# The on-engine transposes of the main expert loop now land in PSUM instead of an SBUF staging buffer, with their waits and readers adapted

A Trainium2 kernel in raw Bass, reviewed for correctness before it was run.

## The reference

~~~python
import math
import jax, jax.numpy as jnp
from jax import lax
import numpy as np
D_MODEL = 1024
BATCH = 1
SEQ = 256
DEPTH = 1
GRID_W = 64
WIN_H = 8
WIN_W = 16
NA_HEADS = 8
NA_HEAD_DIM = 64
NA_WIDTH = NA_HEADS * NA_HEAD_DIM
SG_GROUPS = 4
SG_GROUP_DIM = 128
SG_WIDTH = SG_GROUPS * SG_GROUP_DIM
SG_CHUNK = 128
IN_COLS = 3 * NA_WIDTH + 2 * SG_WIDTH + 2 * D_MODEL
PEER_HEADS = 8
PEER_N_KEYS = 128
PEER_N_EXPERTS = PEER_N_KEYS * PEER_N_KEYS
PEER_KEY_DIM = 256
PEER_HALF = PEER_KEY_DIM // 2
PEER_TOPK = 16
PEER_BLOCK = 128
DN_ALPHA = (2 * DEPTH) ** 0.25
DN_BETA = (8 * DEPTH) ** -0.25
LN_EPS = 1e-5
kernel_name = "hybrid_natten_sgu_peer_deepnorm"
def layer_norm(x, g, b):
    xf = x.astype(jnp.float32)
    mu = jnp.mean(xf, axis=-1, keepdims=True)
    xc = xf - mu
    var = jnp.mean(xc * xc, axis=-1, keepdims=True)
    y = xc * lax.rsqrt(var + LN_EPS)
    return (y * g.astype(jnp.float32) + b.astype(jnp.float32)).astype(x.dtype)
def neighbourhood_attention(q, k, v, rpb):
    b, s, h, dh = q.shape
    rows = s // GRID_W
    kh = min(WIN_H, rows)
    kw = WIN_W
    qg = q.reshape(b, rows, GRID_W, h, dh)
    kg = k.reshape(b, rows, GRID_W, h, dh)
    vg = v.reshape(b, rows, GRID_W, h, dh)
    cols = np.arange(GRID_W)
    col_start = np.clip(cols - kw // 2, 0, GRID_W - kw)
    col_idx = col_start[:, None] + np.arange(kw)[None, :]
    dc = col_idx - cols[:, None] + (WIN_W - 1)
    scale = dh ** -0.5
    def row_block(r):
        rs = jnp.clip(r - kh // 2, 0, rows - kh)
        q_r = lax.dynamic_index_in_dim(qg, r, axis=1, keepdims=False)
        k_r = lax.dynamic_slice_in_dim(kg, rs, kh, axis=1)[:, :, col_idx]
        v_r = lax.dynamic_slice_in_dim(vg, rs, kh, axis=1)[:, :, col_idx]
        dr = rs + jnp.arange(kh) - r + (WIN_H - 1)
        bias = rpb[:, dr[None, :, None], dc[:, None, :]]
        logits = jnp.einsum('bqhd,bkqwhd->bhqkw', q_r, k_r).astype(jnp.float32) * scale
        logits = logits + bias.astype(jnp.float32)[None]
        p = jax.nn.softmax(logits.reshape(b, h, GRID_W, kh * kw), axis=-1)
        p = p.reshape(b, h, GRID_W, kh, kw).astype(v.dtype)
        return jnp.einsum('bhqkw,bkqwhd->bqhd', p, v_r)
    out = lax.map(row_block, jnp.arange(rows))
    return out.transpose(1, 0, 2, 3, 4).reshape(b, s, h * dh)
def spatial_gating(u, v, norm_g, norm_b, w_s, b_s):
    b, s, _ = u.shape
    n = s // SG_CHUNK
    v = layer_norm(v, norm_g, norm_b)
    vc = v.reshape(b, n, SG_CHUNK, SG_GROUPS, SG_GROUP_DIM)
    mixed = jnp.einsum('gpq,bnqgc->bnpgc', w_s, vc) + b_s.T[None, None, :, :, None]
    return u * mixed.reshape(b, s, SG_WIDTH)
def peer_layer(x, wq, subkeys1, subkeys2, u_tab, v_tab):
    b, s, d = x.shape
    xb = x.reshape(b * s // PEER_BLOCK, PEER_BLOCK, d)
    def block(xt):
        q = (xt @ wq).reshape(PEER_BLOCK, PEER_HEADS, PEER_KEY_DIM)
        s1 = jnp.einsum('thd,nd->thn', q[..., :PEER_HALF], subkeys1).astype(jnp.float32)
        s2 = jnp.einsum('thd,nd->thn', q[..., PEER_HALF:], subkeys2).astype(jnp.float32)
        v1, i1 = lax.top_k(s1, PEER_TOPK)
        v2, i2 = lax.top_k(s2, PEER_TOPK)
        cand = (v1[..., :, None] + v2[..., None, :]).reshape(PEER_BLOCK, PEER_HEADS, PEER_TOPK * PEER_TOPK)
        vals, pos = lax.top_k(cand, PEER_TOPK)
        e1 = jnp.take_along_axis(i1, pos // PEER_TOPK, axis=-1)
        e2 = jnp.take_along_axis(i2, pos % PEER_TOPK, axis=-1)
        ids = e1 * PEER_N_KEYS + e2
        g = jax.nn.softmax(vals, axis=-1)
        a = jnp.einsum('td,thkd->thk', xt, u_tab[ids])
        hid = (jax.nn.gelu(a.astype(jnp.float32)) * g).astype(xt.dtype)
        return jnp.einsum('thk,thkd->td', hid, v_tab[ids])
    return lax.map(block, xb).reshape(b, s, d)
def setup_inputs(seed: int = 0) -> dict:
    key = jax.random.key(seed)
    ks = jax.random.split(key, 20)
    f32 = jnp.float32
    nrm = lambda k, shp, sc: jax.random.normal(k, shp, f32) * sc
    L = DEPTH
    return {
        "x": nrm(ks[0], (BATCH, SEQ, D_MODEL), 1.0),
        "w_in": nrm(ks[1], (L, D_MODEL, IN_COLS), D_MODEL ** -0.5),
        "na_rpb": nrm(ks[2], (L, NA_HEADS, 2 * WIN_H - 1, 2 * WIN_W - 1), 0.1),
        "sg_norm_g": 1.0 + nrm(ks[3], (L, SG_WIDTH), 0.02),
        "sg_norm_b": nrm(ks[4], (L, SG_WIDTH), 0.02),
        "sg_spatial_w": nrm(ks[5], (L, SG_GROUPS, SG_CHUNK, SG_CHUNK), SG_CHUNK ** -0.5),
        "sg_spatial_b": 1.0 + nrm(ks[6], (L, SG_GROUPS, SG_CHUNK), 0.02),
        "w_branch_na": nrm(ks[7], (L, NA_WIDTH, D_MODEL), NA_WIDTH ** -0.5),
        "w_branch_sg": nrm(ks[8], (L, SG_WIDTH, D_MODEL), SG_WIDTH ** -0.5),
        "w_out": nrm(ks[9], (L, D_MODEL, D_MODEL), DN_BETA * D_MODEL ** -0.5),
        "ln1_g": 1.0 + nrm(ks[10], (L, D_MODEL), 0.02),
        "ln1_b": nrm(ks[11], (L, D_MODEL), 0.02),
        "peer_wq": nrm(ks[12], (L, D_MODEL, PEER_HEADS * PEER_KEY_DIM), D_MODEL ** -0.5),
        "peer_subkeys1": nrm(ks[13], (L, PEER_N_KEYS, PEER_HALF), PEER_HALF ** -0.5),
        "peer_subkeys2": nrm(ks[14], (L, PEER_N_KEYS, PEER_HALF), PEER_HALF ** -0.5),
        "peer_u": nrm(ks[15], (L, PEER_N_EXPERTS, D_MODEL), D_MODEL ** -0.5),
        "peer_v": nrm(ks[16], (L, PEER_N_EXPERTS, D_MODEL), DN_BETA),
        "ln2_g": 1.0 + nrm(ks[17], (L, D_MODEL), 0.02),
        "ln2_b": nrm(ks[18], (L, D_MODEL), 0.02),
    }
def reference(x, w_in, na_rpb, sg_norm_g, sg_norm_b, sg_spatial_w, sg_spatial_b,
              w_branch_na, w_branch_sg, w_out, ln1_g, ln1_b, peer_wq, peer_subkeys1,
              peer_subkeys2, peer_u, peer_v, ln2_g, ln2_b):
    b, s, _ = x.shape
    splits = np.cumsum([NA_WIDTH, NA_WIDTH, NA_WIDTH, SG_WIDTH, SG_WIDTH, D_MODEL]).tolist()
    for l in range(DEPTH):
        proj = x @ w_in[l]
        q, k, v, su, sv, ga, gb = jnp.split(proj, splits, axis=-1)
        hd = (b, s, NA_HEADS, NA_HEAD_DIM)
        y_na = neighbourhood_attention(q.reshape(hd), k.reshape(hd), v.reshape(hd), na_rpb[l])
        y_sg = spatial_gating(jax.nn.gelu(su), jax.nn.gelu(sv), sg_norm_g[l], sg_norm_b[l],
                              sg_spatial_w[l], sg_spatial_b[l])
        merged = jax.nn.sigmoid(ga) * (y_na @ w_branch_na[l]) + jax.nn.sigmoid(gb) * (y_sg @ w_branch_sg[l])
        x = layer_norm(DN_ALPHA * x + merged @ w_out[l], ln1_g[l], ln1_b[l])
        y_peer = peer_layer(x, peer_wq[l], peer_subkeys1[l], peer_subkeys2[l], peer_u[l], peer_v[l])
        x = layer_norm(DN_ALPHA * x + y_peer, ln2_g[l], ln2_b[l])
    return x
_drawn_inputs = setup_inputs
def setup_inputs(seed=0):
    import zlib
    import numpy as np
    out = dict(_drawn_inputs(seed))
    spreads = {}
    factors = {'na_rpb': 2.869,
     'sg_norm_g': 3.716,
     'sg_norm_b': 3.712,
     'sg_spatial_b': 3.512,
     'ln2_g': 2.87,
     'ln2_b': 2.903}
    for name, (base, spread) in spreads.items():
        noise = np.random.default_rng([zlib.crc32(name.encode()), seed]).standard_normal(out[name].shape)
        drawn = base * np.exp(spread * noise) if base else spread * noise
        out[name] = __import__('jax').numpy.asarray(drawn.astype(out[name].dtype))
    for name, factor in factors.items():
        out[name] = (out[name] * factor).astype(out[name].dtype)
    return out
~~~

## The kernel before

This version passed the check below.

Parts that the change does not touch are left out, as marked.

~~~python
import math
import concourse.bass as bass
from concourse import mybir
F32 = mybir.dt.float32
F32R = mybir.dt.float32r
U32 = mybir.dt.uint32
ALU = mybir.AluOpType
ACT = mybir.ActivationFunctionType
AX_X = mybir.AxisListType.X
P = 128
D = 1024
T = 256
TB = T // P
KD = D // P
HEADS, DH = 8, 64
GRID_W, ROWS = 64, T // 64
WIN_H, WIN_W = 8, 16
RPB_W = 2 * WIN_W - 1
RPB_H = 2 * WIN_H - 1
W5 = 512
KW = W5 // P
GROUPS = 4
PH = 8
NK = 128
TOPK = 16
HALF = TOPK // 2
PAIRS = TOPK + (TOPK - 1) * HALF
SLOTS = PH * TOPK
ALPHA = 2.0 ** 0.25
EPS = 1e-5
LOWEST = -3.0e38
MASKED = -1.0e30
NB = NK
NPRE = 44
GROUP = 4
ROUNDS = (NB - NPRE) // GROUP
CYCLE = 3
CYCLES = ROUNDS // CYCLE
TURNS = (3, 3, 4)
TURNED = (0, 3, 7)
BODY = 4
AHEAD = 2
FILLS = 24
FILL_BLOCK = NB - FILLS
ZEROS = 512
STARTING = 15
NORMING = 30
ZERO_DMAS = 16
ZERO_AT = {c: 2 if c in (7, 9, 11, 13) else 1 for c in range(4, 16)}
CHUNKS = ["q", "k", "v", "sv", "su", "ga0", "ga1", "gb0", "gb1", "sg", "na", "o0", "o1", "w0", "w1", "w2", "w3"]
COL0 = {"q": 0, "k": W5, "v": 2 * W5, "su": 3 * W5, "sv": 4 * W5,
        "ga0": 5 * W5, "ga1": 6 * W5, "gb0": 7 * W5, "gb1": 8 * W5}
NHC = 2 * len(CHUNKS)
JOBS = []
# ... lines 55 to 59 left out
JOB = {n: j for j, (n, _) in enumerate(JOBS)}
JOB_OF_HC = {h: j for j, (_, hs) in enumerate(JOBS) for h in hs}
LAST_HC = {j: hs[-1] for j, (_, hs) in enumerate(JOBS)}
HC = {n: 2 * c for c, n in enumerate(CHUNKS)}
BIAS_HEADS = ((0, 2), (2, 5), (5, HEADS))
BIAS_RUN = (ROWS - 1) * RPB_W + GRID_W
# ... lines 66 to 68 left out
OUT_PARTS = [(0, 0, D), (1, 0, D // 2), (1, D // 2, D // 2)]
PICKS_AT = {HC["w1"]: [0, 1], HC["w1"] + 1: [2], HC["w2"] + 1: [3, 4], HC["w3"]: [5]}
ROUTE_AT = {HC["w2"]: 0, HC["w3"] + 1: 1}
PICKED = 6
BATCHES = ((0, 1, 0, 1), (1, 2, 0, 1), (0, 2, 1, 2), (0, 2, 2, 4), (0, 2, 4, 6), (0, 2, 6, 8))
EARLY = len(ROUTE_AT)
ORDER = [(0, 0, 0, 16), (1, 0, 0, 16), (0, 1, 0, 16), (1, 1, 0, 16), (0, 2, 0, 16), (1, 2, 0, 8), (0, 3, 0, 16),
         (1, 2, 8, 16), (0, 4, 0, 16), (1, 3, 0, 16), (0, 5, 0, 16), (1, 4, 0, 16), (0, 6, 0, 16), (1, 5, 0, 16),
         (0, 7, 0, 16), (1, 6, 0, 16), (1, 7, 0, 16)]
MOST_HEADS = 2
PICK_COST = (1.5, 1.5, 2.3)
def lookup_cost(heads):
    return 0.1 + 0.28 * heads
def route_cost(heads):
    return 14 * lookup_cost(heads)
def pick_costs(n):
    return sum(PICK_COST[m % 3] for m in range(PICKED, n))
def batch_costs(n):
    return pick_costs(6 * BATCHES[n - 1][3]) + sum(route_cost(b[3] - b[2]) for b in BATCHES[EARLY:n])
ALL_COST = batch_costs(len(BATCHES))
def splits_by(cost):
    return int((NPRE - 2) * cost / ALL_COST + 1e-6)
EXP_AFTER = [min(NPRE, 3 + splits_by(batch_costs(n) + pick_costs(6 * BATCHES[n][3]) - pick_costs(6 * BATCHES[n - 1][3])))
             for n in range(EARLY, len(BATCHES))]
Q = 32
NQ = P // Q
def free(ap, *dims, start=0):
    return bass.AP(ap.tensor, ap.offset + start, [list(ap.ap[0]), *[list(d) for d in dims]])
def hybrid_block(nc, x, w_in, na_rpb, sg_norm_g, sg_norm_b, sg_spatial_w, sg_spatial_b, w_branch_na,
                 w_branch_sg, w_out, ln1_g, ln1_b, peer_wq, peer_subkeys1, peer_subkeys2, peer_u,
# ... lines 99 to 101 left out
    def sb(name, shape, at, dt=F32):
        return nc.alloc_sbuf_tensor_at(name, shape, dt, offset=base + int(at))
    ident = sb("ident", [P, P], 0)
    iota = sb("iota", [P, P], 512)
    act_hi = sb("act_hi", [P, KD, T], 1 * K1, F32R)
    act_lo = sb("act_lo", [P, KD, T], 9 * K1, F32R)
    xres = sb("xres", [P, TB, D], 17 * K1)
    w_raw = sb("w_raw", [P, 2, 2 * KW * W5], 25 * K1)
# ... lines 110 to 122 left out
    bias_raw = sb("bias_raw", [P, HEADS, TB, BIAS_RUN], 185 * K1)
    mrg_hi = sb("mrg_hi", [P, KD, T], 121 * K1, F32R)
    mrg_lo = sb("mrg_lo", [P, KD, T], 129 * K1, F32R)
    prob = sb("prob", [P, 2, TB, T], 137 * K1)
    probT = sb("probT", [P, 2, TB, T], 141 * K1)
    yna_hi = sb("yna_hi", [P, KW, T], 145 * K1, F32R)
    yna_lo = sb("yna_lo", [P, KW, T], 149 * K1, F32R)
    ysgT_hi = sb("ysgT_hi", [P, KW, T], 153 * K1, F32R)
    ysgT_lo = sb("ysgT_lo", [P, KW, T], 157 * K1, F32R)
    gates = sb("gates", [P, 2 * KD, T], 161 * K1)
    ln1g = sb("ln1g", [P, D], 177 * K1)
    ln1b = sb("ln1b", [P, D], 181 * K1)
    x1T = sb("x1T", [P, KD, T], 129 * K1)
    sk_raw = sb("sk_raw", [P, 2, P], 203 * K1)
    skT = sb("skT", [P, 2, P], 204 * K1)
    pqT = sb("pqT", [P, 2, KW, T], 161 * K1)
    sc = sb("sc", [P, PH, TB, 2, NK], 89 * K1)
    topv = sb("topv", [P, TB, PH, 2, TOPK], 105 * K1)
    topi = sb("topi", [P, TB, PH, 2, TOPK], 107 * K1, U32)
    topf = sb("topf", [P, TB, PH, 2, TOPK], 109 * K1)
    cand = sb("cand", [P, 2, PAIRS], 111 * K1)
    cand2 = sb("cand2", [P, PAIRS], 113 * K1)
    past = sb("past", [P, TB, PH, TOPK], 128 * K1)
    sc2 = sb("sc2", [P, NK], 114 * K1)
    cv = sb("cv", [P, TB, PH, TOPK], 115 * K1)
    cpos = sb("cpos", [P, TB, PH, TOPK], 116 * K1, U32)
    chalf = sb("chalf", [P, 2, TB, PH, TOPK], 117 * K1, U32)
    chalff = sb("chalff", [P, 2, TB, PH, TOPK], 119 * K1)
    e1f = sb("e1f", [P, TB, SLOTS], 121 * K1)
    e2f = sb("e2f", [P, TB, SLOTS], 122 * K1)
    ids = sb("ids", [P, TB, SLOTS], 123 * K1)
    eq = sb("eq", [P, MOST_HEADS * TOPK, TOPK], 124 * K1)
    H = sb("H", [P, NK * T], 25 * K1)
    u_raw = sb("u_raw", [P, 4, D], 153 * K1)
    uT_hi = sb("uT_hi", [P, 4, KD, P], 169 * K1, F32R)
    uT_lo = sb("uT_lo", [P, 4, KD, P], 185 * K1, F32R)
    uT_raw = sb("uT_raw", [P, 4, KD, P], 185 * K1)
    cell = sb("cell", [P, TB, SLOTS], 201 * K1, U32)
    gw = sb("gw", [P, TB, SLOTS], 202 * K1)
    zeros = sb("zeros", [P, ZEROS], 205 * K1)
    v_raw = sb("v_raw", [P, 4, D], 153 * K1)
    v_hi = sb("v_hi", [P, BODY, D], 169 * K1, F32R)
    v_lo = sb("v_lo", [P, BODY, D], 185 * K1, F32R)
    g_in = sb("g_in", [P, BODY, T], 1 * K1)
    hid_hi = sb("hid_hi", [P, BODY, T], 5 * K1, F32R)
    hid_lo = sb("hid_lo", [P, BODY, T], 9 * K1, F32R)
    ln2g = sb("ln2g", [P, D], 25 * K1)
    ln2b = sb("ln2b", [P, D], 29 * K1)
    g_fill = sb("g_fill", [P, GROUP, P], 203 * K1)
    small = sb("small", [P, 104], 207 * K1)
    stats = small[:, 0:24]
    mv = small[:, 24:28]
    rstd = small[:, 28:30]
    rmax = small[:, 32:36]
    rsum = small[:, 36:40]
    rinv = small[:, 40:44]
    eps = small[:, 44:45]
    bsT = small[:, 48:52]
    gsum = small[:, 52:68]
    ginv = small[:, 68:84]
    column = small[:, 84:86]
    shift = small[:, 86:87]
    ln1gT = small[:, 88:96]
    ln1bT = small[:, 96:104]
    ps = nc.psum_tensor("ps", [P, 8, 512], F32).__enter__()
    weights = nc.dram_tensor("expert_weights", (NB * P, T), F32)
    table = weights.ap()
    table_cells = table.rearrange("e t -> (e t)").unsqueeze(1)
    def block_of(n):
        return NB - NPRE // 2 + n if n < NPRE // 2 else n - NPRE // 2
    def acc(j):
        return ps[:, 2 * (j % 2):2 * (j % 2) + 2, :].rearrange("p a b -> p (a b)")
    names = ["x_in0", "x_in1", "rpb_in0", "rpb_in1", "rpb_in2", "ws_in", "bs_in", "sgn_in", "ln1_in", "sk_in", "ln2_in",
             "w_first", "w_second", "w_hi_first", "w_lo_first", "w_in0", "w_in1", "w_hi_done", "w_lo_done", "w_used", "o1_first", "residual", "acc_free0", "acc_free1",
             "pool_done", "mask_done", "ident_ready", "tp_done", "tp_copied", "score_done", "logit_done",
             "max_done", "exp_done", "prob_ready", "probT_done", "probT_copied", "pv_done", "yna_hi_done",
             "yna_lo_done", "mix_done", "sgln_done", "ysg_done", "ysgT_done", "ysgT_hi_done",
             "ysgT_lo_done", "merged_sum", "mrg_hi_done", "mrg_lo_done", "ln_var", "ln_std", "shift_ready", "first_normed", "second_normed", "x1T_done", "scaled", "x1_ready", "ln1T_in",
             "act_hi_done", "act_lo_done", "pq_first", "pqT_first", "key_scores", "sc_copied", "soft_in", "soft_exp", "route_done",
             "zero_set", "zeroed", "scattered0", "scattered1", "g_in0", "g_in1", "g_in2", "g_in3",
             "g_fill_in0", "g_fill_in1", "g_fill_in2", "g_fill_in3", "fill_hid", "fill_done",
             "u_in0", "u_in1", "u_in2", "u_in3", "v_in0", "v_in1", "v_in2", "v_in3", "u_read", "u_turned", "uT_hi_done", "uT_lo_done", "v_hi_done",
             "v_lo_done", "a_done", "act_done", "hid_done", "hid_m", "hid_h", "y_first", "y_half", "y_done", "out_ready",
             "stored", "dve"]
    s = {n: nc.semaphore(n).__enter__() for n in names}
    class Chain:
        def __init__(self, eng, sem):
            self.eng, self.sem, self.n = eng, sem, 0
        def step(self, ins):
            ins.then_inc(self.sem, 1)
            self.n += 1
            return self.n
        def wait(self, n=None):
            self.eng.wait_ge(self.sem, self.n if n is None else n)
    u_dram = peer_u[0]
    v_dram = peer_v[0]
    def chunk_source(n):
        if n in COL0:
            return w_in[0, :, COL0[n]:COL0[n] + W5].rearrange("(p k) n -> p k n", p=P)
        if n in ("na", "sg"):
            w = w_branch_na if n == "na" else w_branch_sg
            return w[0].rearrange("(k p) n -> p k n", p=P)
        c = int(n[1]) * W5
        if n[0] == "w":
            return peer_wq[0, :, c:c + W5].rearrange("(p k) n -> p k n", p=P)
        return w_out[0, :, c:c + W5].rearrange("(k p) n -> p k n", p=P)
    def half_source(hc):
        c = hc // 2
        raw = w_raw[:, c % 2, :]
        if CHUNKS[c] in ("na", "sg"):
            return raw.rearrange("p (k n) -> p k n", k=KW)[:, :, (hc % 2) * W5:(hc % 2 + 1) * W5]
        return raw.rearrange("p (k n) -> p k n", k=KD)[:, (hc % 2) * KW:(hc % 2 + 1) * KW, :]
    blocks = nc.Block()
    block = blocks.__enter__()
    @block.sync
    def _(sp):
# ... lines 239 to 245 left out
        for c, n in enumerate(CHUNKS):
            if c >= 2:
                sp.wait_ge(s["w_lo_done"], 2 * (c - 1))
            dst = w_raw[:, c % 2, :].rearrange("p (k n) -> p k n", k=KW if n in ("na", "sg") else KD)
            if c == 0:
                sp.dma_start(dst[:, 0:KW // 2, :], chunk_source(n)[:, 0:KW // 2, :]).then_inc(s["w_first"], 16)
                for t in range(TB):
                    sp.dma_start(xres[:, t, :], x[0, t * P:(t + 1) * P, :]).then_inc(s[f"x_in{t}"], 16)
                sp.dma_start(dst[:, KW // 2:KW, :], chunk_source(n)[:, KW // 2:KW, :]).then_inc(s["w_second"], 16)
                sp.dma_start(dst[:, KW:KD, :], chunk_source(n)[:, KW:KD, :]).then_inc(s["w_in0"], 16)
            else:
                sp.dma_start(dst, chunk_source(n)).then_inc(s[f"w_in{c % 2}"], 16)
# ... lines 258 to 268 left out
            if c == 5:
                sp.dma_start(ln1g[:], ln1_g[0:1, :].broadcast_to([P, D])).then_inc(s["ln1_in"], 16)
                sp.dma_start(ln1b[:], ln1_b[0:1, :].broadcast_to([P, D])).then_inc(s["ln1_in"], 16)
                sp.dma_start(ln1gT, ln1_g[0].rearrange("(p k) -> p k", k=KD)).then_inc(s["ln1T_in"], 16)
                sp.dma_start(ln1bT, ln1_b[0].rearrange("(p k) -> p k", k=KD)).then_inc(s["ln1T_in"], 16)
        def load_u(b, slot):
            sp.dma_start(u_raw[:, slot, :], u_dram[bass.ds(b * P, P), :]).then_inc(s[f"u_in{slot}"], 16)
        def load_u_squares(b, slot):
            rows = u_dram[bass.ds(b * P, P), :].rearrange("(c i) (a m) -> a i c m", c=NQ, a=NQ)
            for a in range(NQ):
                sp.dma_start(u_raw[a * Q:(a + 1) * Q, slot, :].rearrange("p (c m) -> p c m", c=NQ), rows[a]) \
                    .then_inc(s[f"u_in{slot}"], 16)
        def load_v(b, slot):
# ... lines 282 to 423 left out
    def _(act):
        def split_act(n, first_tp):
            for g in range(4):
                act.wait_ge(s["tp_done"], first_tp + g + 1)
                act.activation(act_hi[:, 2 * g:2 * g + 2, :].rearrange("p a b -> p (a b)"), ps[:, 4 + g, :],
                               ACT.Copy).then_inc(s["act_hi_done"], 1)
        def copy_constants():
            act.wait_ge(s["tp_done"], 5)
            act.activation(wsT[:].rearrange("p a b -> p (a b)"), ps[:, 4, :], ACT.Copy).then_inc(s["tp_copied"], 1)
            act.wait_ge(s["tp_done"], 6)
            act.activation(skT[:].rearrange("p a b -> p (a b)"), ps[:, 5, 0:2 * P], ACT.Copy) \
# ... lines 435 to 464 left out
        def copy_probT(h):
            act.wait_ge(s["probT_done"], h + 1)
            if h >= 2:
                act.wait_ge(s["pv_done"], h - 1)
            act.activation(probT[:, h % 2].rearrange("p a b -> p (a b)"), ps[:, 5, :], ACT.Copy) \
                .then_inc(s["probT_copied"], 1)
        def yna_split(pair):
            act.wait_ge(s["pv_done"], 2 * pair + 2)
            act.activation(yna_hi[:, pair, :], ps[:, 6, 0:T], ACT.Copy).then_inc(s["yna_hi_done"], 1)
        def ysg_split(b):
            act.wait_ge(s["ysgT_done"], b + 1)
            act.activation(ysgT_hi[:, 2 * b:2 * b + 2, :].rearrange("p a b -> p (a b)"), ps[:, 7, :],
                           ACT.Copy).then_inc(s["ysgT_hi_done"], 1)
        def sqrt_var(n, cols):
            act.wait_ge(s["ln_var"], TB * (n + 1))
            act.activation(rstd[:, 0:cols], mv.rearrange("p (b s) -> p b s", s=2)[:, 0:cols, 1], ACT.Sqrt,
                           bias=eps).then_inc(s["ln_std"], 1)
        def first_query():
            act.wait_ge(s["pq_first"], 1)
            act.activation(pqT[:, 0, 0:2].rearrange("p a b -> p (a b)"), acc(JOB["w0"])[:, 0:2 * T], ACT.Copy) \
                .then_inc(s["pqT_first"], 1)
        def copy_scores(h0, h1):
            act.wait_ge(s["key_scores"], h1)
            act.activation(sc[:, h0:h1].rearrange("p a b c d -> p (a b c d)"),
                           ps[:, 4 + h0 % 2:5 + (h1 - 1) % 2, :].rearrange("p a b -> p (a b)"),
                           ACT.Copy).then_inc(s["sc_copied"], 1)
        def round_uT(read, banks, dst):
            act.wait_ge(s["u_read"], read + 1)
            act.activation(dst.rearrange("p a b -> p (a b)"), ps[:, banks:banks + 2, :].rearrange("p a b -> p (a b)"),
                           ACT.Copy).then_inc(s["uT_hi_done"], 1)
        def route_exp(n):
            act.wait_ge(s["soft_in"], n + 1)
# ... lines 497 to 499 left out
        for hc in range(NHC + 2):
            if hc < NHC:
                c = hc // 2
                if hc == 0:
                    act.wait_ge(s["w_first"], 16)
                    act.activation(w_hi[:, 0, 0:KW // 2], half_source(0)[:, 0:KW // 2], ACT.Copy) \
                        .then_inc(s["w_hi_first"], 1)
                    split_act(0, 0)
# ... lines 508 to 512 left out
                k0 = 0 if hc else KW // 2
                act.activation(w_hi[:, hc % 2, k0:KW], half_source(hc)[:, k0:KW], ACT.Copy).then_inc(s["w_hi_done"], 1)
            if hc == HC["w1"]:
                first_query()
# ... lines 517 to 535 left out
                    ysg_split(b)
            if hc in (HC["na"] + 2, HC["na"] + 3):
                i = hc - HC["na"] - 2
                act.wait_ge(s["merged_sum"], i + 1)
                act.activation(mrg_hi[:, 4 * i:4 * i + 4, :].rearrange("p a b -> p (a b)"),
                               gates[:, 4 * i:4 * i + 4, :].rearrange("p a b -> p (a b)"), ACT.Copy,
                               scale=0.5).then_inc(s["mrg_hi_done"], 1)
            if hc == NHC - 1:
                act.wait_ge(s["x1_ready"], TB)
                for n in range(2):
                    round_uT(n, 6 - 4 * n, uT_hi[:, n])
            if hc == HC["w0"]:
                sqrt_var(1, TB)
                act.wait_ge(s["shift_ready"], 1)
                act.activation(xres[:, 1, :], xres[:, 1, :], ACT.Identity, bias=shift, scale=rstd[:, 1:2]) \
                    .then_inc(s["second_normed"], 1)
                act.wait_ge(s["ln1T_in"], 32)
                for k in range(KD):
                    act.wait_ge(s["tp_done"], 6 + k // 2 + 1)
                    act.activation(x1T[:, k, :], ps[:, 4 + k // 2, k % 2 * T:(k % 2 + 1) * T], ACT.Identity,
                                   bias=ln1bT[:, k:k + 1], scale=ln1gT[:, k:k + 1]).then_inc(s["x1T_done"], 1)
            if HC["w0"] + 3 <= hc and (hc - HC["w0"] - 3) % 2 == 0 and (hc - HC["w0"] - 3) // 2 < 4:
                i = (hc - HC["w0"] - 3) // 2
                copy_scores(2 * i + (i == 0), 2 * i + 2)
            if ROUTE_AT.get(hc) == 1:
                route_exp(1)
        def gelu(n, bank, b):
            act.wait_ge(s["a_done"], n + 1)
            act.activation(H[:, bass.ds(b * T, T)], ps[:, bank, 0:T], ACT.Gelu_apprx_tanh) \
                .then_inc(s["act_done"], 1)
        def round_turned(turned, slot):
            act.wait_ge(s["u_turned"], turned)
            act.activation(uT_hi[:, slot].rearrange("p a b -> p (a b)"),
                           uT_raw[:, slot].rearrange("p a b -> p (a b)"), ACT.Copy).then_inc(s["uT_hi_done"], 1)
        for n in range(NPRE):
            if n + 2 <= NPRE:
                round_uT(n + 2, 6 - 4 * (n % 2), uT_hi[:, (n + 2) % 4])
                for batch, after in enumerate(EXP_AFTER, EARLY):
                    if after == n + 2:
                        route_exp(batch)
            else:
                round_turned(1, 1)
            gelu(n, n % 2, block_of(n))
        def main_step(j, r, k, tail):
            turned = sum(TURNS) * j + TURNED[r]
            if k < 2:
                round_turned(turned + (k + 2), k + 2)
            elif not tail:
                if k == 3:
                    round_turned(sum(TURNS) * j + (sum(TURNS) + 1 if r == 2 else TURNED[r + 1] + 1), 1)
                elif r == 1:
                    round_turned(sum(TURNS) * j + TURNED[2], 0)
                else:
                    round_uT(2 * j + (NPRE + (r + 2) // 2), 6, uT_hi[:, 0])
            n = GROUP * r + NPRE + k
            gelu(CYCLE * GROUP * j + n, 4 + k % 2, CYCLE * GROUP * j + block_of(n))
        def round_v(m, k, landed):
            act.wait_ge(s[f"v_in{k}"], landed)
            for d in range(2):
                act.activation(v_hi[:, k, d * 512:(d + 1) * 512], v_raw[:, k, d * 512:(d + 1) * 512],
                               ACT.Copy).then_inc(s["v_hi_done"], 1)
        act.wait_ge(s["route_done"], len(BATCHES))
        with act.Fori(0, CYCLES - 1) as j:
            for r in range(CYCLE):
                for k in range(GROUP):
                    main_step(j, r, k, False)
        for r in range(CYCLE):
# ... lines 603 to 614 left out
    def _(dve):
        ch = Chain(dve, s["dve"])
        def split_act(first_tp, first_hi):
            for g in range(4):
                dve.wait_ge(s["act_hi_done"], first_hi + g + 1)
                dst = act_lo[:, 2 * g:2 * g + 2, :].rearrange("p a b -> p (a b)")
                hi = act_hi[:, 2 * g:2 * g + 2, :].rearrange("p a b -> p (a b)").bitcast(F32)
                dve.tensor_tensor(dst, ps[:, 4 + g, :], hi, ALU.subtract).then_inc(s["act_lo_done"], 1)
        def row_stats(src, t, q):
            ch.step(dve.bn_stats(stats[:, 12 * t + 6 * q:12 * t + 6 * q + 6], src[:, t, 512 * q:512 * q + 512]))
# ... lines 625 to 628 left out
        def normed(n, src, g, b, dst, done, gb_in, parts):
            dve.wait_ge(gb_in, 32)
            dve.wait_ge(s["ln_var"], TB * (n + 1))
            for t in range(TB):
                ch.step(dve.scalar_tensor_tensor(dst[:, t, :], src[:, t, :], mv[:, 2 * t:2 * t + 1], g[:],
                                                 ALU.subtract, ALU.mult))
                if t == 0:
                    dve.wait_ge(s["ln_std"], n + 1)
# ... lines 637 to 641 left out
        def logits(h):
# ... lines 643 to 646 left out
            dve.scalar_tensor_tensor(prob[:, h % 2], ps[:, 4, :].rearrange("p (b k) -> p b k", b=TB), DH ** -0.5,
                                     free(bias[:, h, 0, :], (T, TB), (-1, T), start=T - 1),
                                     ALU.mult, ALU.add).then_inc(s["logit_done"], 1)
            dve.wait_ge(s["logit_done"], h + 1)
# ... lines 651 to 662 left out
        def yna_split(pair):
            dve.wait_ge(s["yna_hi_done"], pair + 1)
            dve.tensor_tensor(yna_lo[:, pair, :], ps[:, 6, 0:T], yna_hi[:, pair, :].bitcast(F32),
                              ALU.subtract).then_inc(s["yna_lo_done"], 1)
        def gate_spatial(b):
            dve.wait_ge(s["bs_in"], 16)
# ... lines 669 to 674 left out
        def ysg_split(b):
            dve.wait_ge(s["ysgT_hi_done"], b + 1)
            hi = ysgT_hi[:, 2 * b:2 * b + 2, :].rearrange("p a b -> p (a b)").bitcast(F32)
            dve.tensor_tensor(ysgT_lo[:, 2 * b:2 * b + 2, :].rearrange("p a b -> p (a b)"),
                              ps[:, 7, :], hi, ALU.subtract).then_inc(s["ysgT_lo_done"], 1)
        def merge(j):
            name = JOBS[j][0]
# ... lines 682 to 695 left out
        def rest_merged(i):
            dve.wait_ge(s["mrg_hi_done"], i + 1)
            hi = mrg_hi[:, 4 * i:4 * i + 4, :].rearrange("p a b -> p (a b)").bitcast(F32)
            dve.scalar_tensor_tensor(mrg_lo[:, 4 * i:4 * i + 4, :].rearrange("p a b -> p (a b)"),
                                     gates[:, 4 * i:4 * i + 4, :].rearrange("p a b -> p (a b)"), 0.5, hi,
                                     ALU.mult, ALU.subtract).then_inc(s["mrg_lo_done"], 1)
        def residual(i):
            j = JOB["o0"] + i
# ... lines 704 to 734 left out
        def pick(n):
# ... lines 736 to 739 left out
            else:
# ... lines 741 to 748 left out
                top16(cv[:, t, h, :], cpos[:, t, h, :], c, cand2[:])
        def rest_uT(n, banks, slot):
            dve.wait_ge(s["uT_hi_done"], n + 1)
            dve.tensor_tensor(uT_lo[:, slot].rearrange("p a b -> p (a b)"),
                              ps[:, banks:banks + 2, :].rearrange("p a b -> p (a b)"),
                              uT_hi[:, slot].rearrange("p a b -> p (a b)").bitcast(F32), ALU.subtract) \
                .then_inc(s["uT_lo_done"], 1)
        def pre_split(before, cost):
            for n in range(2 + splits_by(before), 2 + splits_by(before + cost)):
                rest_uT(n, 6 - 4 * (n % 2), n % 4)
            return before + cost
        def route(batch, spent):
# ... lines 761 to 767 left out
            best = free(cv[:, t0, h0, :], (SLOTS, t1 - t0), (TOPK, heads), (0, TOPK))
            dve.tensor_tensor(g4, cv[:, ts, hs, :], best, ALU.subtract).then_inc(s["soft_in"], 1)
            flat = cpos[:, ts, hs, :].rearrange("p t h k -> p t (h k)")
            ch.step(dve.tensor_scalar(chalf[:, 0, ts, hs, :].rearrange("p t h k -> p t (h k)"), flat, 3, None,
# ... lines 772 to 788 left out
            for t in range(t0, t1):
                for f, dst in enumerate((e1f, e2f)):
                    same = eq[:, 0:heads * TOPK]
                    e = same.rearrange("p (h j) a -> p h j a", h=heads)
                    rank = free(chalff[:, f, t, hs.start, :], (1, heads * TOPK), (0, TOPK))
                    ch.wait()
                    ch.step(dve.tensor_tensor(same, rank, free(iota[:, 0:1], (0, heads * TOPK), (1, TOPK)),
                                              ALU.is_equal))
                    keys = free(topf[:, t, hs.start, f, :], (2 * TOPK, heads), (0, TOPK), (1, TOPK))
                    spent = pre_split(spent, step)
                    ch.wait()
# ... lines 800 to 811 left out
            dve.wait_ge(s["soft_exp"], batch + 1)
            total = free(gsum, (PH, t1 - t0), (1, heads), start=t0 * PH + h0)
            inverse = free(ginv, (PH, t1 - t0), (1, heads), start=t0 * PH + h0)
            ch.step(dve.tensor_reduce(total, g4, AX_X, ALU.add))
            ch.wait()
            ch.step(dve.reciprocal(inverse, total))
            ch.wait()
            dve.tensor_tensor(g4, g4, inverse.unsqueeze(3).broadcast_to([P, t1 - t0, heads, TOPK]), ALU.mult) \
                .then_inc(s["route_done"], 1)
            return pre_split(spent, step)
        for hc in range(NHC + 2):
            if hc < NHC:
                if hc == 0:
                    dve.wait_ge(s["w_hi_first"], 1)
                    dve.tensor_tensor(w_lo[:, 0, 0:KW // 2], half_source(0)[:, 0:KW // 2],
                                      w_hi[:, 0, 0:KW // 2].bitcast(F32), ALU.subtract).then_inc(s["w_lo_first"], 1)
                    split_act(0, 0)
                k0 = 0 if hc else KW // 2
                dve.wait_ge(s["w_hi_done"], hc + 1)
                dve.tensor_tensor(w_lo[:, hc % 2, k0:KW], half_source(hc)[:, k0:KW], w_hi[:, hc % 2, k0:KW].bitcast(F32),
                                  ALU.subtract).then_inc(s["w_lo_done"], 1)
            if hc in (HC["na"] + 2, HC["na"] + 3):
                rest_merged(hc - HC["na"] - 2)
# ... lines 835 to 859 left out
            if hc == HC["w0"]:
                means_and_variances(2)
                dve.wait_ge(s["ln_std"], 2)
                ch.step(dve.reciprocal(rstd[:, 0:TB], rstd[:, 0:TB]))
                ch.wait()
                dve.scalar_tensor_tensor(shift, mv[:, 2:3], -1.0, rstd[:, 1:2], ALU.mult, ALU.mult) \
                    .then_inc(s["shift_ready"], 1)
                dve.tensor_scalar(xres[:, 0, :], xres[:, 0, :], mv[:, 0:1], rstd[:, 0:1], ALU.subtract,
                                  ALU.mult).then_inc(s["first_normed"], 1)
                for g in range(4):
                    hi = act_hi[:, 2 * g:2 * g + 2, :]
                    dve.wait_ge(s["x1T_done"], 2 * g + 2)
                    dve.tensor_copy(hi, x1T[:, 2 * g:2 * g + 2, :]).then_inc(s["act_hi_done"], 1)
                    dve.wait_ge(s["act_hi_done"], 4 + g + 1)
                    dve.tensor_tensor(act_lo[:, 2 * g:2 * g + 2, :], x1T[:, 2 * g:2 * g + 2, :], hi.bitcast(F32),
                                      ALU.subtract).then_inc(s["act_lo_done"], 1)
            if hc == NHC - 1:
                for n in range(2):
                    rest_uT(n, 6 - 4 * n, n)
            if HC["w0"] < hc <= HC["w0"] + TB:
                complete_rows(hc - HC["w0"] - 1)
            if hc in PICKS_AT:
                for n in PICKS_AT[hc]:
                    pick(n)
            if hc in ROUTE_AT:
                route(ROUTE_AT[hc], 0.0)
        spent = 0.0
        for batch in range(EARLY, len(BATCHES)):
            for n in range(6 * BATCHES[batch][2], 6 * BATCHES[batch][3]):
                pick(n)
                spent = pre_split(spent, PICK_COST[n % 3])
            spent = route(batch, spent)
        def turn(n, slot, landed):
            dve.wait_ge(s[f"u_in{slot}"], landed)
            dve.wait_ge(s["a_done"], n - 3)
            dve.transpose(uT_raw[:, slot].rearrange("p k (c i) -> p c k i", c=NQ),
                          u_raw[:, slot, :].rearrange("p (c j k) -> p c k j", c=NQ, k=KD)).then_inc(s["u_turned"], 1)
        def rest_turned(n, slot):
            dve.wait_ge(s["uT_hi_done"], n + 1)
            dve.tensor_tensor(uT_lo[:, slot].rearrange("p a b -> p (a b)"),
                              uT_raw[:, slot].rearrange("p a b -> p (a b)"),
                              uT_hi[:, slot].rearrange("p a b -> p (a b)").bitcast(F32), ALU.subtract) \
                .then_inc(s["uT_lo_done"], 1)
        with dve.Fori(0, CYCLES) as j:
            for r in range(CYCLE):
                n = CYCLE * GROUP * j + (NPRE + GROUP * r)
                for k in range(1, GROUP):
                    before = 8 * NPRE if k == 1 else 0
                    turn(n + k, k, 16 * NQ * CYCLE * j + (before + 16 * NQ * (r + 1)))
                    if k == 1 and r < 2:
                        rest_uT(n, 6, 0)
                    else:
                        rest_turned(n + (k - 1), k - 1)
                if r == 1:
                    turn(n + GROUP, 0, (2 + NQ) * 16 * j + (8 * NPRE + (2 + NQ) * 16))
                rest_turned(n + (GROUP - 1), GROUP - 1)
        def fill_hidden(b, place, landed):
            dve.wait_ge(s[f"g_fill_in{place}"], landed)
            dve.tensor_tensor(g_fill[:, place, :], H[:, bass.ds(b * T, P)], g_fill[:, place, :], ALU.mult) \
                .then_inc(s["fill_hid"], 1)
        for k in range(GROUP):
            fill_hidden(NB - GROUP + k, k, 16)
        dve.wait_ge(s["act_done"], NB)
        with dve.Fori(1, FILLS // GROUP) as i:
            for k in range(GROUP):
                fill_hidden(GROUP * i + (FILL_BLOCK - GROUP + k), k, 16 * i + 16)
        def rest_v(m, slot):
            for d in range(2):
                dve.wait_ge(s["v_hi_done"], 2 * m + d + 1)
                dve.tensor_tensor(v_lo[:, slot, d * 512:(d + 1) * 512], v_raw[:, slot, d * 512:(d + 1) * 512],
                                  v_hi[:, slot, d * 512:(d + 1) * 512].bitcast(F32),
                                  ALU.subtract).then_inc(s["v_lo_done"], 1)
        def hidden(m, b, place, landed, head, second):
            c = P if second else 0
            slot = place
            cells = g_in[:, place, c:T]
            dve.wait_ge(s[f"g_in{place}"], landed)
            dve.tensor_tensor(cells, H[:, bass.ds(b * T + c, T - c)], cells, ALU.mult).then_inc(s["hid_m"], 1)
            dve.wait_ge(s["hid_m"], m + 1)
            if not head:
                dve.wait_ge(s["y_done"], m - (BODY - 1))
            dve.tensor_copy(hid_hi[:, slot, c:T], cells).then_inc(s["hid_h"], 1)
            dve.wait_ge(s["hid_h"], m + 1)
            dve.tensor_tensor(hid_lo[:, slot, c:T], cells, hid_hi[:, slot, c:T].bitcast(F32),
                              ALU.subtract).then_inc(s["hid_done"], 1)
        def four(i, head, mixed, ahead=4):
            for k in range(BODY):
                b = BODY * i + (k - FILLS) if not mixed else 3 * i + k if k < 3 else i + FILL_BLOCK
                hidden(BODY * i + k, b, k, 16 * i + 16, head, mixed and k == 3)
                if k < ahead:
                    rest_v(BODY * i + (k + AHEAD), (k + AHEAD) % BODY)
        dve.wait_ge(s["act_done"], NPRE // 2 + BODY)
        for m in range(AHEAD):
            rest_v(m, m)
        dve.wait_ge(s["fill_done"], FILLS)
        four(0, True, True)
        dve.wait_ge(s["act_done"], NB)
        with dve.Fori(1, FILLS) as i:
            four(i, False, True)
# ... lines 959 to 971 left out
        def centre(t):
            dve.wait_ge(s["ln_var"], 2 * TB + t + 1)
            ch.step(dve.scalar_tensor_tensor(xres[:, t, :], xres[:, t, :], mv[:, 2 * t:2 * t + 1], ln2g[:],
                                             ALU.subtract, ALU.mult))
        def scale(t):
            dve.wait_ge(s["ln_std"], 2 + t + 1)
# ... lines 978 to 997 left out
    def _(pe):
        pe.wait_ge(s["ident_ready"], 3)
        def columns(ap, k):
            return ap.rearrange("p (c k) -> p c k", k=KD)[:, :, k]
        def transpose_rows(ready, wait_free):
            for t, g in ((t, g) for t in range(TB) for g in range(4)):
# ... lines 1004 to 1187 left out
        def expert_inputs(slot, bank):
            for k in range(KD):
                for part in range(3):
                    ins = pe.matmul(ps[:, bank, 0:T], (uT_hi, uT_hi, uT_lo)[part][:, slot, k, :],
                                    (act_hi, act_lo, act_hi)[part][:, k, :],
                                    start=(k == 0 and part == 0), stop=(k == KD - 1 and part == 2))
            ins.then_inc(s["a_done"], 1)
        def pre_four(i, head, last):
            for k in range(4):
                n = 4 * i + k
                pe.wait_ge(s["uT_lo_done"], n + 1)
                if not (last and k == 3):
                    transpose_u(32 * i + 16 * ((k + 2) // 2 + 1), k % 2, 6 - 4 * (k % 2))
                if not (head and k < 2):
                    pe.wait_ge(s["act_done"], n - 1)
                expert_inputs(k, k % 2)
        pre_four(0, True, False)
# ... lines 1205 to 1207 left out
        def main_four(j, r, last):
            for k in range(GROUP):
                n = CYCLE * GROUP * j + (NPRE + GROUP * r + k)
                pe.wait_ge(s["uT_lo_done"], n + 1)
                pe.wait_ge(s["act_done"], n - 1)
                expert_inputs(k, 4 + k % 2)
                if k == 1 and r != 1 and not last:
# ... lines 1215 to 1269 left out
_INS = ["x", "w_in", "na_rpb", "sg_norm_g", "sg_norm_b", "sg_spatial_w", "sg_spatial_b", "w_branch_na",
        "w_branch_sg", "w_out", "ln1_g", "ln1_b", "peer_wq", "peer_subkeys1", "peer_subkeys2", "peer_u",
        "peer_v", "ln2_g", "ln2_b"]
_OUTS = [((1, T, D), "float32")]
def kernel(**inputs):
# ... lines 1275 to 1280 left out
    for name in _INS:
# ... lines 1282 to 1286 left out
        args.append(nc.dram_tensor(f"in_{name}_dram", a.shape, _mybir.dt.from_np(a.dtype), kind="ExternalInput").ap())
    for i, (shape, dtype) in enumerate(_OUTS):
        dt = _mybir.dt.from_np(_np.dtype(dtype))
        args.append(nc.dram_tensor(f"out_{i}_dram", shape, dt, kind="ExternalOutput").ap())
# ... lines 1291 to 1295 left out
~~~

## The change

In the main expert loop the Vector engine transposes most blocks of `peer_u` into `uT_raw`, an SBUF buffer sharing its bytes with `uT_lo`. The change sends those transposes to PSUM banks, so the rounding pass on the Scalar engine and the remainder pass on the Vector engine read PSUM, as they already do for blocks transposed on the Tensor engine. The aliasing with `uT_lo` disappears, and with it the wait on `a_done` before each transpose. One helper, `rest_uT`, then serves both kinds of block.

~~~diff
--- before.py
+++ after.py
@@ -155,9 +155,8 @@
     H = sb("H", [P, NK * T], 25 * K1)
     u_raw = sb("u_raw", [P, 4, D], 153 * K1)
     uT_hi = sb("uT_hi", [P, 4, KD, P], 169 * K1, F32R)
     uT_lo = sb("uT_lo", [P, 4, KD, P], 185 * K1, F32R)
-    uT_raw = sb("uT_raw", [P, 4, KD, P], 185 * K1)
     cell = sb("cell", [P, TB, SLOTS], 201 * K1, U32)
     gw = sb("gw", [P, TB, SLOTS], 202 * K1)
     zeros = sb("zeros", [P, ZEROS], 205 * K1)
     v_raw = sb("v_raw", [P, 4, D], 153 * K1)
@@ -189,8 +188,10 @@
     table = weights.ap()
     table_cells = table.rearrange("e t -> (e t)").unsqueeze(1)
     def block_of(n):
         return NB - NPRE // 2 + n if n < NPRE // 2 else n - NPRE // 2
+    def turned_into(slot):
+        return (6, 2, 0, 2)[slot]
     def acc(j):
         return ps[:, 2 * (j % 2):2 * (j % 2) + 2, :].rearrange("p a b -> p (a b)")
     names = ["x_in0", "x_in1", "rpb_in0", "rpb_in1", "rpb_in2", "ws_in", "bs_in", "sgn_in", "ln1_in", "sk_in", "ln2_in",
              "w_first", "w_second", "w_hi_first", "w_lo_first", "w_in0", "w_in1", "w_hi_done", "w_lo_done", "w_used", "o1_first", "residual", "acc_free0", "acc_free1",
@@ -565,9 +566,10 @@
                 .then_inc(s["act_done"], 1)
         def round_turned(turned, slot):
             act.wait_ge(s["u_turned"], turned)
             act.activation(uT_hi[:, slot].rearrange("p a b -> p (a b)"),
-                           uT_raw[:, slot].rearrange("p a b -> p (a b)"), ACT.Copy).then_inc(s["uT_hi_done"], 1)
+                           ps[:, turned_into(slot):turned_into(slot) + 2, :].rearrange("p a b -> p (a b)"),
+                           ACT.Copy).then_inc(s["uT_hi_done"], 1)
         for n in range(NPRE):
             if n + 2 <= NPRE:
                 round_uT(n + 2, 6 - 4 * (n % 2), uT_hi[:, (n + 2) % 4])
                 for batch, after in enumerate(EXP_AFTER, EARLY):
@@ -890,17 +892,12 @@
                 spent = pre_split(spent, PICK_COST[n % 3])
             spent = route(batch, spent)
         def turn(n, slot, landed):
             dve.wait_ge(s[f"u_in{slot}"], landed)
-            dve.wait_ge(s["a_done"], n - 3)
-            dve.transpose(uT_raw[:, slot].rearrange("p k (c i) -> p c k i", c=NQ),
+            if slot == 2:
+                dve.wait_ge(s["act_done"], n - 2)
+            dve.transpose(free(ps[:, turned_into(slot), :], (Q, NQ), (P, KD), (1, Q)),
                           u_raw[:, slot, :].rearrange("p (c j k) -> p c k j", c=NQ, k=KD)).then_inc(s["u_turned"], 1)
-        def rest_turned(n, slot):
-            dve.wait_ge(s["uT_hi_done"], n + 1)
-            dve.tensor_tensor(uT_lo[:, slot].rearrange("p a b -> p (a b)"),
-                              uT_raw[:, slot].rearrange("p a b -> p (a b)"),
-                              uT_hi[:, slot].rearrange("p a b -> p (a b)").bitcast(F32), ALU.subtract) \
-                .then_inc(s["uT_lo_done"], 1)
         with dve.Fori(0, CYCLES) as j:
             for r in range(CYCLE):
                 n = CYCLE * GROUP * j + (NPRE + GROUP * r)
                 for k in range(1, GROUP):
@@ -908,12 +905,12 @@
                     turn(n + k, k, 16 * NQ * CYCLE * j + (before + 16 * NQ * (r + 1)))
                     if k == 1 and r < 2:
                         rest_uT(n, 6, 0)
                     else:
-                        rest_turned(n + (k - 1), k - 1)
+                        rest_uT(n + (k - 1), turned_into(k - 1), k - 1)
                 if r == 1:
                     turn(n + GROUP, 0, (2 + NQ) * 16 * j + (8 * NPRE + (2 + NQ) * 16))
-                rest_turned(n + (GROUP - 1), GROUP - 1)
+                rest_uT(n + (GROUP - 1), turned_into(GROUP - 1), GROUP - 1)
         def fill_hidden(b, place, landed):
             dve.wait_ge(s[f"g_fill_in{place}"], landed)
             dve.tensor_tensor(g_fill[:, place, :], H[:, bass.ds(b * T, P)], g_fill[:, place, :], ALU.mult) \
                 .then_inc(s["fill_hid"], 1)
~~~

## The check

The check is the build for the chip, then a run in the instruction-level simulator with its race detector on. The run must end, and the outputs must be finite and agree with the reference within bounds. The ways it can end:

A. it passes
B. a data race: two accesses to the same memory (SBUF, PSUM or DRAM) that nothing orders, a PSUM bank conflict among them
C. a semaphore race: a wait that different increments can meet, or an increment or clear that is not ordered with a wait and can change what the wait sees
D. deadlock or hang: instructions wait on each other for ever, whether the build finds the cycle, the simulator stops, or the run times out
E. NaN or inf turns up in an output or on the way
F. wrong values: finite, but they differ from the reference by more than the check allows
G. a read of memory that was never written or still holds another tile's data, or an access out of bounds
H. the build refuses the kernel: no space, an operand or instruction that the hardware rules do not allow, or a check of the builder such as low-precision accumulation
I. the chip stops the program with an error

## The review, before the run

**Bank map.** `turned_into` gives slot 0 banks 6-7, slots 1 and 3 banks 2-3, and slot 2 banks 0-1. Main-loop matmuls and `gelu` use banks 4-5 (`expert_inputs(k, 4 + k % 2)`). Tensor-engine transposes for slot 0 go to banks 6-7.

**Entry into banks 0-1.** The prologue's `expert_inputs(k, k % 2)` and `gelu` own these banks until block 43. The first slot-2 turn is block 46, and its wait is `act_done >= 46 - 2 = 44`, which is every prologue `gelu`. Safe.

**Entry into banks 2-3.** The last Tensor-engine write here is read 43, since `last and k == 3` skips read 45. `pre_split` reaches `rest_uT(43, 2, 3)` because `splits_by(ALL_COST)` is 42. That call waits for `uT_hi_done >= 44`, so the Scalar read has finished too. `turn(45, 1, ...)` follows it on the Vector engine.

**Steady state, banks 2-3.** The Vector order in a round is:
- turn 1, rest 0
- turn 2, rest 1
- turn 3, rest 2
- (turn of next slot 0 when r is 1), rest 3

Slot 3 overwrites slot 1 only after rest 1. Slot 1 of the next round overwrites slot 3 only after rest 3. Each rest waits for `uT_hi_done`, so the Scalar read is ordered as well.

**Banks 6-7.** The slot-0 turn at the end of r = 1 follows that round's `rest_uT(n, 6, 0)`. The Tensor engine transposes only at `k == 1 and r != 1`, after `uT_lo_done >= n + 1` for slot 1. That count includes the slot-0 remainder. No two engines touch one bank unordered.

**Dropped `a_done` wait.** `uT_lo[slot]` must not be overwritten while block m-4 is being multiplied. `rest_uT(m)` waits for `uT_hi_done >= m + 1`. The Scalar engine rounds block m only after `gelu(m - 3)`, which waited for `a_done >= m - 2`. The prologue already relies on this chain.

**Read after write.** A turn raises `u_turned`, the Scalar engine waits on it and raises `uT_hi_done`, and the Vector engine waits on that before reading the bank. The same-engine dependence passes through semaphores.

**Counts.** There are ten turns per cycle, with `TURNED` at 0, 3 and 7. `round_turned` asks for 2 and 3 past that base, then 7 or the next round's first. These are unchanged and consistent. `uT_hi_done` and `uT_lo_done` still rise once per block.

**Deadlock.** A slot-2 turn now needs `gelu(n - 1)`, where n is the first block of the round. That needs `rest_uT(n - 1)` and `turn(n + 1, 1)`, both earlier on the Vector engine, and the Scalar step before it needs an earlier turn or, through `u_read`, a Tensor-engine transpose that follows earlier remainders. The last cycle has the same shape. No cycle.

**Layout and rules.** `free(..., (Q, NQ), (P, KD), (1, Q))` addresses 32c + 128k + i with a maximum of 1023, exactly two banks and the old order. Data are fp32, so PSUM's four-byte write rule holds. `rest_uT` has one PSUM and one SBUF tensor input; the Trainium skill's PSUM page allows one from PSUM. Values are bit-for-bit those of the old path.

**After the loop.** The fills and `hidden` come later in Vector order, and the last `expert_inputs` needed every `uT_lo_done`. Later Tensor-engine use of these banks is therefore ordered after both readers.

**Least trust.** `turn(n + 3, 3, ...)` writes banks 2-3 directly after `rest_uT(n + 1, 2, 1)` reads them, with only program order on one engine between them. `turn(n + 1, 1, ...)` after the previous round's slot 3 is the same. This is write-after-read. The skill's VectorE page reports stale data for same-engine read-after-write, not for this direction. A strict detector could still object. A smaller doubt is whether the builder accepts a PSUM destination for the Vector transpose, which that page lists as going to SBUF.

A 78%, B 9%, C 1%, D 3%, E 1%, F 2%, G 1%, H 4%, I 1%.

Forecast: A

## The result

The version failed with a data race.

~~~text
RaceCondition: Single-core race (core 0)
WRITE(ps) without proper synchronization with prior op READ(ps) which is DVE instruction #607, but this WRITE is only synchronized with DVE instructions through #605.
Prior Instruction I-3825 : DVE TensorTensor wait:S[uT_hi_done]>=44 out=[dt.float32r@uT_lo_103_set+3072:[[4096, 128], [1, 1024]]] in=[dt.float32@ps_set+1024:[[4096, 128], [1, 1024]], dt.float32@uT_hi_102_set+3072:[[4096, 128], [1, 1024]]] op=AluOpType.subtract  update:S[uT_lo_done]++1
Current Instruction I-3836 : DVE StreamTranspose wait:S[u_in1]>=R[DVE_tmp_3833] out=[dt.float32@ps_set+1024:[[4096, 128], [32, 4], [128, 8], [1, 32]]] in=[dt.float32@u_raw_101_set+1024:[[4096, 128], [256, 4], [1, 8], [8, 32]]]  update:S[u_turned]++1
~~~

## The repair

A later version passed the same check. Against the failing version:

~~~diff
--- before.py
+++ after.py
@@ -183,20 +183,20 @@
     shift = small[:, 86:87]
     ln1gT = small[:, 88:96]
     ln1bT = small[:, 96:104]
     ps = nc.psum_tensor("ps", [P, 8, 512], F32).__enter__()
     weights = nc.dram_tensor("expert_weights", (NB * P, T), F32)
     table = weights.ap()
     table_cells = table.rearrange("e t -> (e t)").unsqueeze(1)
     def block_of(n):
         return NB - NPRE // 2 + n if n < NPRE // 2 else n - NPRE // 2
-    def turned_into(slot):
-        return (6, 2, 0, 2)[slot]
+    def turned_into(r, slot):
+        return 6 if slot == 0 else (2, 0)[(r + slot + 1) % 2]
     def acc(j):
         return ps[:, 2 * (j % 2):2 * (j % 2) + 2, :].rearrange("p a b -> p (a b)")
     names = ["x_in0", "x_in1", "rpb_in0", "rpb_in1", "rpb_in2", "ws_in", "bs_in", "sgn_in", "ln1_in", "sk_in", "ln2_in",
              "w_first", "w_second", "w_hi_first", "w_lo_first", "w_in0", "w_in1", "w_hi_done", "w_lo_done", "w_used", "o1_first", "residual", "acc_free0", "acc_free1",
              "pool_done", "mask_done", "ident_ready", "tp_done", "tp_copied", "score_done", "logit_done",
              "max_done", "exp_done", "prob_ready", "probT_done", "probT_copied", "pv_done", "yna_hi_done",
              "yna_lo_done", "mix_done", "sgln_done", "ysg_done", "ysgT_done", "ysgT_hi_done",
              "ysgT_lo_done", "merged_sum", "mrg_hi_done", "mrg_lo_done", "ln_var", "ln_std", "shift_ready", "first_normed", "second_normed", "x1T_done", "scaled", "x1_ready", "ln1T_in",
              "act_hi_done", "act_lo_done", "pq_first", "pqT_first", "key_scores", "sc_copied", "soft_in", "soft_exp", "route_done",
@@ -558,41 +558,42 @@
             if HC["w0"] + 3 <= hc and (hc - HC["w0"] - 3) % 2 == 0 and (hc - HC["w0"] - 3) // 2 < 4:
                 i = (hc - HC["w0"] - 3) // 2
                 copy_scores(2 * i + (i == 0), 2 * i + 2)
             if ROUTE_AT.get(hc) == 1:
                 route_exp(1)
         def gelu(n, bank, b):
             act.wait_ge(s["a_done"], n + 1)
             act.activation(H[:, bass.ds(b * T, T)], ps[:, bank, 0:T], ACT.Gelu_apprx_tanh) \
                 .then_inc(s["act_done"], 1)
-        def round_turned(turned, slot):
+        def round_turned(turned, banks, slot):
             act.wait_ge(s["u_turned"], turned)
             act.activation(uT_hi[:, slot].rearrange("p a b -> p (a b)"),
-                           ps[:, turned_into(slot):turned_into(slot) + 2, :].rearrange("p a b -> p (a b)"),
+                           ps[:, banks:banks + 2, :].rearrange("p a b -> p (a b)"),
                            ACT.Copy).then_inc(s["uT_hi_done"], 1)
         for n in range(NPRE):
             if n + 2 <= NPRE:
                 round_uT(n + 2, 6 - 4 * (n % 2), uT_hi[:, (n + 2) % 4])
                 for batch, after in enumerate(EXP_AFTER, EARLY):
                     if after == n + 2:
                         route_exp(batch)
             else:
-                round_turned(1, 1)
+                round_turned(1, turned_into(0, 1), 1)
             gelu(n, n % 2, block_of(n))
         def main_step(j, r, k, tail):
             turned = sum(TURNS) * j + TURNED[r]
             if k < 2:
-                round_turned(turned + (k + 2), k + 2)
+                round_turned(turned + (k + 2), turned_into(r, k + 2), k + 2)
             elif not tail:
                 if k == 3:
-                    round_turned(sum(TURNS) * j + (sum(TURNS) + 1 if r == 2 else TURNED[r + 1] + 1), 1)
+                    round_turned(sum(TURNS) * j + (sum(TURNS) + 1 if r == 2 else TURNED[r + 1] + 1),
+                                 turned_into((r + 1) % CYCLE, 1), 1)
                 elif r == 1:
-                    round_turned(sum(TURNS) * j + TURNED[2], 0)
+                    round_turned(sum(TURNS) * j + TURNED[2], turned_into(r, 0), 0)
                 else:
                     round_uT(2 * j + (NPRE + (r + 2) // 2), 6, uT_hi[:, 0])
             n = GROUP * r + NPRE + k
             gelu(CYCLE * GROUP * j + n, 4 + k % 2, CYCLE * GROUP * j + block_of(n))
         def round_v(m, k, landed):
             act.wait_ge(s[f"v_in{k}"], landed)
             for d in range(2):
                 act.activation(v_hi[:, k, d * 512:(d + 1) * 512], v_raw[:, k, d * 512:(d + 1) * 512],
                                ACT.Copy).then_inc(s["v_hi_done"], 1)
@@ -885,37 +886,39 @@
                     pick(n)
             if hc in ROUTE_AT:
                 route(ROUTE_AT[hc], 0.0)
         spent = 0.0
         for batch in range(EARLY, len(BATCHES)):
             for n in range(6 * BATCHES[batch][2], 6 * BATCHES[batch][3]):
                 pick(n)
                 spent = pre_split(spent, PICK_COST[n % 3])
             spent = route(batch, spent)
-        def turn(n, slot, landed):
+        def turn(n, r, slot, landed):
+            banks = turned_into(r, slot)
             dve.wait_ge(s[f"u_in{slot}"], landed)
-            if slot == 2:
+            dve.wait_ge(s["uT_lo_done"], n - (1 if slot == 3 or (r, slot) == (0, 1) else 3 if slot == 0 else 2))
+            if (r, slot) == (0, 2):
                 dve.wait_ge(s["act_done"], n - 2)
-            dve.transpose(free(ps[:, turned_into(slot), :], (Q, NQ), (P, KD), (1, Q)),
+            dve.transpose(free(ps[:, banks, :], (Q, NQ), (P, KD), (1, Q)),
                           u_raw[:, slot, :].rearrange("p (c j k) -> p c k j", c=NQ, k=KD)).then_inc(s["u_turned"], 1)
         with dve.Fori(0, CYCLES) as j:
             for r in range(CYCLE):
                 n = CYCLE * GROUP * j + (NPRE + GROUP * r)
                 for k in range(1, GROUP):
                     before = 8 * NPRE if k == 1 else 0
-                    turn(n + k, k, 16 * NQ * CYCLE * j + (before + 16 * NQ * (r + 1)))
+                    turn(n + k, r, k, 16 * NQ * CYCLE * j + (before + 16 * NQ * (r + 1)))
                     if k == 1 and r < 2:
                         rest_uT(n, 6, 0)
                     else:
-                        rest_uT(n + (k - 1), turned_into(k - 1), k - 1)
+                        rest_uT(n + (k - 1), turned_into(r, k - 1), k - 1)
                 if r == 1:
-                    turn(n + GROUP, 0, (2 + NQ) * 16 * j + (8 * NPRE + (2 + NQ) * 16))
-                rest_uT(n + (GROUP - 1), turned_into(GROUP - 1), GROUP - 1)
+                    turn(n + GROUP, 2, 0, (2 + NQ) * 16 * j + (8 * NPRE + (2 + NQ) * 16))
+                rest_uT(n + (GROUP - 1), turned_into(r, GROUP - 1), GROUP - 1)
         def fill_hidden(b, place, landed):
             dve.wait_ge(s[f"g_fill_in{place}"], landed)
             dve.tensor_tensor(g_fill[:, place, :], H[:, bass.ds(b * T, P)], g_fill[:, place, :], ALU.mult) \
                 .then_inc(s["fill_hid"], 1)
         for k in range(GROUP):
             fill_hidden(NB - GROUP + k, k, 16)
         dve.wait_ge(s["act_done"], NB)
         with dve.Fori(1, FILLS // GROUP) as i:
             for k in range(GROUP):
~~~

## Why

The message names two Vector-engine instructions.

- **Prior read.** The TensorTensor reads `ps` from element 1024. With 512 fp32 per bank, that is banks 2-3. It also reads `uT_hi` at 3072, which is slot 3, and waits for `uT_hi_done` >= 44. This is `rest_uT(43, 2, 3)`, issued by `pre_split`, whose range ends at 2 + 42 = 44.
- **Current write.** The StreamTranspose reads `u_raw` at 1024, which is slot 1, and writes `ps` from element 1024. This is `turn(n + k, k, ...)` with k = 1. The latest earlier read of these banks is block 43's, so it is the first turn of the first trip, `turn(45, 1, ...)`.

The banks coincide because `return (6, 2, 0, 2)[slot]` sends slot 1 to bank 2, where the prologue's odd blocks also lay. For slot 1, `turn` waits only on `dve.wait_ge(s[f"u_in{slot}"], landed)`. That tells of the arrival of a DMA. It does not tell that `rest_uT(43, 2, 3)` has finished reading.

The detector did not count position in the Vector queue as completion here. It finds the write synchronized through instruction #605, and the read is #607. This is a write-after-read on one engine with no semaphore between the two.

Before the change, the transposes wrote SBUF, and no Vector instruction in the main loop wrote these banks. The staging bytes were shared with `uT_lo`, and `dve.wait_ge(s["a_done"], n - 3)` covered them. The Tensor engine multiplies block n-4 only after that block's `uT_lo_done`, so the wait also proved that the Vector engine's own earlier work on the slot was complete.

Restoring that wait alone would not be enough. For n = 45 it implies only `uT_lo_done` >= 42, and block 43 needs 44 (not run).

**What the repair does.** The cure is the new wait on `uT_lo_done` in `turn`. For `turn(45, 0, 1, ...)` the amount is 45 - 1 = 44, which is exactly the completion of `rest_uT(43, 2, 3)`. The other amounts fit the new bank order:

- Block 46 writes bank 0 and waits for 44. In that first trip `act_done` >= 44 guards the prologue's use.
- Block 47 writes bank 2, last read for block 45, and waits for 46.
- Block 49 writes bank 0, last read for 46, and waits for 47.
- Block 50 writes bank 2, last read for 47, and waits for 48.
- Block 51 writes bank 0, last read for 49, and waits for 50.
- Block 52 writes bank 6, last read for 48, and waits for 49.
- Block 57 writes bank 2, last read for 55, and waits for 56.

Each awaited increment comes earlier in Vector order than the turn, so no wait blocks itself. This is real ordering, because the increment is attached to the reading instruction.

The rotation `(2, 0)[(r + slot + 1) % 2]` does not remove the reported conflict. For r = 0 it gives banks 2, 0, 2 for slots 1 to 3, as before. It lets the slot-1 turns of rounds 1 and 2 wait for an older remainder, n - 2 in place of n - 1. The new parameters of `round_turned` and of the calls carry it, and in `turn` the round also selects the waits. Narrowing the `act_done` wait to `(r, slot) == (0, 2)` is likewise no part of the cure.

The smallest repair that the evidence supports keeps `(6, 2, 0, 2)` and adds a wait for `uT_lo_done` >= n - 1 in slots 1 and 3. Slot 2 is already covered through `act_done`, `a_done` and `uT_lo_done` (not run).

The message reports one pair, so whether the detector would also have reported slot 3 after slot 1, or slot 0 in bank 6, is not shown. The write's order after #605 comes from the `ch.wait()` in `route` that follows the `reciprocal` into `inverse`.

## On a chip

Nothing shown settles whether a chip would compute wrong values here. The Trainium skill's "VectorE: DVE Perf Modes" measures stale data for a Vector read after a Vector write with no semaphore between them, and says that an instruction which is not held may start before its predecessor has finished, but it measures nothing for a write after a read. Only the checker's objection is established.

## The review in hindsight

The review found the cause and chose the wrong letter. Its "Least trust" paragraph names `turn` writing banks 2-3 after a `rest_uT` read with "only program order on one engine between them", yet it gave B 9%.

The step that went wrong stands earlier. Under "Entry into banks 2-3" it closed exactly the reported pair with "`turn(45, 1, ...)` follows it on the Vector engine", and "No two engines touch one bank unordered" asked only about pairs of different engines. It assumed that a place later in the queue counts as order for a write after a read.

The code gave a hint the other way. The Vector stream guards its own earlier results with waits on its own semaphores: `dve.wait_ge(s["logit_done"], h + 1)`, `dve.wait_ge(s["hid_m"], m + 1)` and `ch.wait()`. The `hid_m` wait guards a read after a write, so this is a hint about the other direction and not a proof.

The check of the dropped `a_done` wait was right about the Tensor engine. It did not ask what that wait also proved about earlier Vector work. Listing the waits of `turn` for slot 1 would have left `u_in1` alone, with no path in the printed code to `uT_lo_done` >= 44.

The build doubt about a PSUM destination did not come true: the transpose reached the simulator.

## What to carry to other kernels

When a buffer moves to banks that are used again, list for each new write the last readers and writers of those banks on every engine, the writing engine included if it is the Vector engine, and find the semaphore waits or explicit drains that prove them complete. This detector did not accept program order on the Vector engine for a write after a read. When a wait is removed, work out everything it implied through other engines, and compute the number that the new reuse needs: here 44.
